# A change to a kernel

A Trainium2 kernel in raw Bass. Each change is traced through the code before it is run; then its result is given, and at the end why.

## The inputs

From the reference program:

~~~python
D_MODEL = 1024
BATCH = 1
SEQ = 256
DEPTH = 2
N_MIXERS = 2
N_RET_LAYERS = (DEPTH + 1) // 2
N_MLA_LAYERS = DEPTH // 2
DN_ALPHA = (2.0 * DEPTH) ** 0.25
DN_BETA = (8.0 * DEPTH) ** -0.25
LN_EPS = 1e-5
ROPE_BASE = 10000.0
RET_HEADS = 4
RET_DK = D_MODEL // RET_HEADS
RET_DV = 2 * RET_DK
RET_HK = RET_HEADS * RET_DK
RET_HV = RET_HEADS * RET_DV
RET_IN = 2 * RET_HK + 2 * RET_HV
RET_CHUNK = 128
MLA_HEADS = 8
MLA_NOPE = 128
MLA_ROPE = 64
MLA_VDIM = 128
MLA_Q_RANK = 384
MLA_KV_RANK = 256
MLA_IN = MLA_Q_RANK + MLA_KV_RANK + MLA_ROPE
MLA_QBLOCK = 128
PEER_HEADS = 8
PEER_NKEYS = 128
PEER_EXPERTS = PEER_NKEYS * PEER_NKEYS
PEER_DKEY = 256
PEER_HALF = PEER_DKEY // 2
PEER_TOPK = 16
PEER_TOKEN_BLOCK = 128
DEPTH_2 = 1
CHUNK = 64
QBLK = 128
MEM_LEN = 256
EPS = 1e-6
POOL_WIDTH = D_MODEL // 4
POOL_GROUPS = 4
POOL_GDIM = POOL_WIDTH // POOL_GROUPS
POOL_WINDOWS = (2, 4, 8, 16)
RWKV_WIDTH = D_MODEL // 4
RWKV_HEAD = 64
RWKV_HEADS = RWKV_WIDTH // RWKV_HEAD
def setup_inputs(seed=0):
    out = dict(first_inputs(seed))
    for name, value in second_inputs(seed + 1).items():
        if name != "x":
            out[name + "_2"] = value
    return out
def setup_inputs(seed=0):
    import zlib
    import numpy as np
    out = dict(_drawn_inputs(seed))
    spreads = {}
    factors = {'ret_gn_g': 8.0,
     'ret_gn_b': 7.889,
     'mla_q_norm': 8.0,
     'mla_kv_norm': 8.0,
     'mix_norm_g_2': 2.836,
     'pool_scale_2': 7.436,
     'rwkv_w2_2': 7.55,
     'rwkv_a0_2': 5.796,
     'rwkv_k_k_2': 6.921,
     'rwkv_k_a_2': 4.163,
     'rwkv_ln_w_2': 8.0,
     'rwkv_ln_b_2': 8.0,
     'diff_q_norm_2': 6.175,
     'diff_k_norm_2': 6.185,
     'diff_lk1_2': 4.37,
     'diff_lk2_2': 4.976,
     'diff_subln_2': 5.862,
     'xa_norm_g_2': 8.0,
     'mem_norm_g_2': 8.0,
     'xa_q_norm_2': 8.0,
     'xa_k_norm_2': 8.0,
     'ffn_norm_g_2': 12.47,
     'ffn_conv_b_2': 17.614}
    for name, (base, spread) in spreads.items():
        noise = np.random.default_rng([zlib.crc32(name.encode()), seed]).standard_normal(out[name].shape)
        drawn = base * np.exp(spread * noise) if base else spread * noise
        out[name] = __import__('jax').numpy.asarray(drawn.astype(out[name].dtype))
    for name, factor in factors.items():
        out[name] = (out[name] * factor).astype(out[name].dtype)
    return out
~~~

## The kernel

This version passes the check below. Parts that the changes do not touch are left out, as marked.

~~~python
from contextlib import ExitStack
import numpy as np
import concourse.bass as bass
from concourse import mybir
F32 = mybir.dt.float32
F32R = mybir.dt.float32r
I32 = mybir.dt.int32
U32 = mybir.dt.uint32
BF16 = mybir.dt.bfloat16
ALU = mybir.AluOpType
ACT = mybir.ActivationFunctionType
AX = mybir.AxisListType.X
P = 128
T = 256
TB = T // P
D = 1024
KD = D // P
BANK = 512
RING = 3
SPLIT = 3
SLOT = 1024
SB_AT = 16512
# ... lines 23 to 25 left out
RET_HEADS, RET_DK, RET_DV = 4, 256, 512
RET_HV = RET_HEADS * RET_DV
MLA_HEADS, NOPE, ROPE, VDIM = 8, 128, 64, 128
# ... lines 29 to 55 left out
BY_POOL = 48
EXP_AFTER = 42
TURN_AFTER = 44
# ... lines 59 to 65 stand in the diff
           "X3A", "X3B", "sc1", "T3A", "W3A", "T3B", "W3B", "pool2",
           "X4A", "X4B", "sc2", "T4A", "W4A", "T4B", "W4B", "AkV",
           "X5A", "X5B", "sc3", "W5A", "W5B", "AVA", "AVB", "QM", "pT", "st0", "st1", "st2", "y", "pv", "oT", "gT"]
VEC_TOLD = ["kk2", "zm_act", "zm", "L", "Lp", "lamsum", "rk", "btB", "qkvar", "qkinv", "ktB", "aoff0", "mabR", "T0", "makR", "k_n",
            "T1A", "T1B", "sm0", "T2A", "T2B", "mx0", "sm1", "T3A", "T3B", "mx1", "poolT", "sm2", "T4A", "T4B", "mx2", "comb0",
            "poolhT", "sm3", "T5A", "T5B", "mx3", "G1A", "comb1", "QM", "S0", "S1", "S2", "ovar", "o", "yvar", "diff", "gated", "rwkv"]
# ... lines 72 to 84 left out
    for phase in phases:
# ... lines 86 to 118 left out
def constants():
    out = {}
    out["c_ident"] = np.eye(P, dtype=np.float32)
    out["c_iota"] = np.tile(np.arange(P, dtype=np.float32), (P, 1))
# ... lines 123 to 140 left out
    before = np.tile(np.concatenate([s < t, s <= t], 1).astype(np.float32), (2, 1))
# ... lines 142 to 147 left out
def columns(x):
    def cols(v, p):
# ... lines 150 to 161 left out
def turned(x):
    u = np.asarray(x["peer_u"]).reshape(-1, NK, NK, KD, P)
    keys = np.asarray(x["peer_sub_keys"]).reshape(-1, 2, PH, NK, P)
    return {"u_turned": np.ascontiguousarray(u.transpose(0, 1, 4, 3, 2)),
            "keys_turned": np.ascontiguousarray(keys.transpose(0, 1, 4, 2, 3))}
class Count:
    def __init__(self, n=0):
        self.n = n
    def up(self, by=1):
        self.n = self.n + by
        return self.n
# ... lines 173 to 175 left out
    def next(self):
        return self.mark(self.step)
    def mark(self, sem, by=1):
        n = self.counts.setdefault(id(sem), Count())
        self.last = (sem, n.up(by))
        return sem, by
# ... lines 182 to 184 left out
class Banks:
    def __init__(self, served):
        self.served = served
        self.lent = {who: Count() for who in served}
        self.of = {}
    def lend(self, banks, who):
        n = self.lent[who].up()
        for b in banks:
            self.of[b] = (self.served[who], n)
        return self.served[who], n
class Steps:
    def __init__(self, sem, names):
        self.sem, self.names = sem, names
        self.at = {name: i + 1 for i, name in enumerate(names)}
    def of(self, name):
        return self.sem, self.at[name]
# ... lines 201 to 204 left out
class Memory:
    def __init__(self, base, start, size):
        self.base, self.at, self.end = base, start, start + size
    def take(self, *dims, parts=P):
        n = int(np.prod(dims))
        assert self.at + n <= self.end, ("SBUF", dims, self.at, self.end)
        v = self.base[0:parts, self.at:self.at + n]
        self.at += n
        if len(dims) == 1:
            return v
        names = "abcde"[:len(dims)]
        return v.rearrange(f"p ({' '.join(names)}) -> p {' '.join(names)}", **dict(zip(names, dims)))
# ... lines 217 to 219 left out
def build(nc, x, out, phases=PHASES):
    ctx = ExitStack()
    with ctx:
        def sem(name):
            return ctx.enter_context(nc.semaphore(name))
        ARENA = 32768
        LASTING = TB * D + 2 * P + RING * SLOT + 3072 + 4 * T + 640
# ... lines 227 to 229 left out
        ident = lasting.take(P)
        iota = lasting.take(P)
# ... lines 232 to 236 left out
        stats = lasting.take(4, 2, 6)
        mv = lasting.take(2, 2)
        var8 = lasting.take(8, 2)
        rstd = lasting.take(16)
        misc = lasting.take(512)
        norm_cols = misc[:, 128:128 + KD * (2 * 4 + 3)]
        rounded = nc.alloc_sbuf_tensor_at("rounded", [P, 2 * KD * T + 2 * SPLIT * SLOT], F32R,
                                          offset=SB_AT + 4 * (LASTING + ARENA))
        split_parts = Memory(rounded, 0, 2 * KD * T + 2 * SPLIT * SLOT)
        hT = split_parts.take(2, KD, T)
# ... lines 247 to 250 left out
        half_parts = Memory(halves, 0, 5120)
        ij_onehot = half_parts.take(2, 2, 4, P)
        gate_onehot = half_parts.take(2, 3, 4, P)
        hid = Memory(sb, pair_at + 2560, 768).take(3, T)
        full = Memory(sb, pair_at + 2560, 512).take(2, T)
        small = nc.alloc_sbuf_tensor_at("small", [P, 5 * T + P], BF16, offset=SB_AT + 4 * (pair_at + 3328))
        small_parts = Memory(small, 0, 5 * T + P)
        routes = small_parts.take(5, T)
        iota_half = small_parts.take(P)
        hid_back = Memory(sb, pair_at, 1024).take(4, T)
# ... lines 261 to 266 stand in the diff
        def ps(b0, n, parts=P):
            return psum[0:parts, b0:b0 + n, :].rearrange("p a b -> p (a b)")
        ring_loaded = [sem(f"ring_loaded{n}") for n in range(RING)]
        chunks_done = sem("chunks_done")
        psum_for_vec, psum_for_act = sem("psum_for_vec"), sem("psum_for_act")
        vec_served, act_served = sem("vec_served"), sem("act_served")
        vec_for_act, act_for_vec = sem("vec_for_act"), sem("act_for_vec")
        vec_for_pe, act_for_pe = sem("vec_for_pe"), sem("act_for_pe")
        vec_step, act_step, pool_step = sem("vec_step"), sem("act_step"), sem("pool_step")
        onehots_made, onehots_used = sem("onehots_made"), sem("onehots_used")
        gates_placed = sem("gates_placed")
        gelu_done, multiplied = sem("gelu_done"), sem("multiplied")
        hid_stored = [sem(f"hid_stored{n}") for n in range(3)]
        hid_loaded = [sem(f"hid_loaded{n}") for n in range(4)]
        weights_hi, weights_ready = sem("weights_hi"), sem("weights_ready")
# ... lines 282 to 287 stand in the diff
        pe_told, vec_told = Steps(mix_pe, PE_TOLD), Steps(mix_vec, VEC_TOLD)
        act_told, pool_told = Steps(mix_act, ACT_TOLD), Steps(mix_pool, POOL_TOLD)
        plan = weight_plan(phases)
        begin, end, n_chunks = {}, {}, 0
        for key, chunks in plan:
            begin[key] = n_chunks
            n_chunks += len(chunks)
            end[key] = n_chunks
        chunk_size = {begin[key] + i: (k, sum(w for _, w in runs))
                      for key, chunks in plan for i, (_, _, _, k, runs) in enumerate(chunks)}
        hi_count, tile_count, split_count, pool_count = {}, {}, {}, {}
        for key, chunks in plan:
# ... lines 300 to 309 left out
        def whole(name):
            a = x[name]
            dims = "abcdef"[:len(a.shape)]
            return a.rearrange(f"{' '.join(dims)} -> ({' '.join(dims)})")
        params, norms, gains, A = {}, {}, {}, {}
        def param(phase, dst, src):
            params.setdefault(phase, []).append((dst, src))
        def everywhere(ap, parts=P):
            return ap.partition_broadcast(parts)
# ... lines 319 to 322 left out
        for phase in phases:
            m = arena()
            a = A[phase] = {}
            if phase == "retention":
# ... lines 327 to 331 left out
                a["tmp"] = m.take(2, 4, T)
                a["gn"] = m.take(2, RET_HV)
                a["ahead"] = m.take(2, TB * T)
                a["cos"], a["sin"] = m.take(T), m.take(T)
# ... lines 336 to 346 stand in the diff
            if phase.startswith("peer"):
                l = int(phase[-1])
                a["G"] = m.take(NK, T)
                up = arena()
                up.take(2, D)
# ... lines 352 to 458 left out
            if phase == "cross":
# ... lines 460 to 464 left out
                param(phase, a["mem"], x["mem_2"][0].rearrange("(b p) d -> p b d", p=P))
                a["norm"] = a["v"]
                param(phase, a["norm"][:, 0, :], everywhere(x["mem_norm_g_2"][0]))
                param(phase, a["gain"][:, 0, :], everywhere(x["xa_k_norm_2"][0]))
                param(phase, a["gain"][:, 1, :], everywhere(x["xa_q_norm_2"][0]))
            if phase == "ffn":
                a["hn"], a["hid"] = m.take(TB, D), m.take(FF_TILES, T)
                a["conv"] = m.take(2, 4, T)
                a["taps_bias"] = m.take(4 * FF_TILES)
# ... lines 474 to 479 stand in the diff
        group_after = {}
        for g in range(GROUPS):
# ... lines 482 to 489 left out
        def _(sync):
# ... lines 491 to 497 left out
            def load(n, k, src):
                if n >= RING:
                    sync.wait_ge(*split_done(n - RING))
                cols = src.shape[-1] * (src.shape[1] if len(src.shape) == 3 else 1)
# ... lines 502 to 523 left out
            def mixer_params(count):
                if len(mixers_left) == len(params["mixers"]):
                    sync.wait_ge(phase_done, phases.index("mixers"))
                for dst, src in mixers_left[:count]:
                    sync.dma_start(dst, src).then_inc(params_loaded, 16)
# ... lines 529 to 558 left out
        loads, norm_loads, at, norms_at = {}, {}, 0, 0
        for phase in phases:
# ... lines 561 to 564 left out
        def _(gp):
            own = Last(pool_step)
            def done():
                gp.wait_ge(*own.last)
# ... lines 569 to 605 left out
            for phase in phases:
                if phase.startswith("peer"):
                    for n in range(begin[phase + "_u"], begin[phase + "_u"] + BY_POOL):
                        gp.wait_ge(tile_hi, tile_count[n])
                        gp.tensor_tensor(ring_lo[:, n % SPLIT, :], ring[:, n % RING, :], ring_hi[:, n % SPLIT, :].bitcast(F32),
                                         ALU.subtract).then_inc(pool_split, 1)
# ... lines 612 to 614 left out
        def _(pe):
            banks = Banks({"v": vec_served, "a": act_served})
            to_pe, act_to_pe = Count(), Count()
            def hold(bs):
                for who, served in banks.served.items():
                    owed = [banks.of[b][1] for b in bs if b in banks.of and banks.of[b][0] is served]
                    if owed:
                        pe.wait_ge(served, max(owed))
# ... lines 623 to 631 left out
            def panel(key, lhs, form, b0, tiles, fed=None, streamed=False, between=None):
                kk = end[key] - begin[key]
                for k in range(kk):
                    if between is not None:
                        between(k)
                    if fed is not None and k >= fed and k % 4 == 0:
                        pe.wait_ge(vec_for_pe, to_pe.up())
                    if streamed and k % 2 == 0:
                        pe.wait_ge(vec_for_pe, to_pe.up())
                    n = begin[key] + k
                    arrived(n)
                    w, act_ = parts(n), lhs(k)
                    todo = []
                    if form == "tokens":
                        for tb in range(TB):
                            for c in range(0, tiles, BANK):
                                todo.append((ps(b0 + 2 * tb + c // BANK, 1)[:, 0:min(BANK, tiles - c)],
                                             [v[:, tb * P:(tb + 1) * P] for v in act_],
                                             [v[:, c:min(c + BANK, tiles)] for v in w], True))
                    else:
                        for i in range(tiles):
                            todo.append((ps(b0 + i // 2, 1)[:, (i % 2) * T:(i % 2) * T + T],
                                         [v[:, i * P:(i + 1) * P] for v in w], act_, i % 2 == 0))
                    for i, (o, a, b, first) in enumerate(todo):
                        mm = passes(o, a, b, k == 0 and first, k == kk - 1)
                        if key in LAST_KEY and k == kk - 1 and i == len(todo) // 2 - 1:
                            mm.then_inc(psum_for_vec, 1)
                    mm.then_inc(chunks_done, 1)
            def transpose_in(src, n_k, k_rows=P, b0=0, who="vv"):
                per = BANK // T
                nb = n_k // per
                for k in range(n_k):
                    for tb in range(TB):
                        mm = pe.transpose(ps(b0 + k // per, 1, k_rows)[:, (k % per) * T + tb * P:(k % per) * T + (tb + 1) * P],
                                          src(k, tb), ident)
                    if k == n_k // 2 - 1:
                        mm.then_inc(psum_for_vec, 1)
                mm.then_inc(psum_for_act if who == "va" else psum_for_vec, 1)
                return [banks.lend(range(b0, b0 + nb // 2), "v"), banks.lend(range(b0 + nb // 2, b0 + nb), who[1])]
            def wait_all(tokens):
                for s, v in tokens:
                    pe.wait_ge(s, v)
            def stream_T(src, first=False):
# ... lines 675 to 681 stand in the diff
                        mm = pe.transpose(ps(k // 2, 1)[:, (k % 2) * T + tb * P:(k % 2) * T + (tb + 1) * P],
                                          src[:, tb, k * P:(k + 1) * P], ident)
                        if tb == TB - 1 and k % 2:
                            mm.then_inc(psum_for_vec, 1)
                            banks.lend([k // 2], "v")
            def split_of(v):
                return lambda k: (v[:, 0, k, :], v[:, 1, k, :])
            hk = split_of(hT)
# ... lines 690 to 696 stand in the diff
                        panel(f"ret_in{n}", hk, "features", b0, 8, streamed=(n == 0))
                    else:
                        panel(f"ret_in{n}", hk, "tokens", b0, 1024)
                    tok = banks.lend(range(b0, b0 + 4), who)
                    if n == 1:
                        rotated = tok
                    if n == 3:
                        v_ready = tok
                pe.wait_ge(*rotated)
                hold(range(4, 8))
                for hd in range(RET_HEADS):
                    for mb in range(TB):
                        for d in range(2):
                            mm = pe.matmul(ps(4 + hd, 1)[:, mb * T:(mb + 1) * T],
                                           a["kT"][:, 2 * hd + d, mb * P:(mb + 1) * P], a["qT"][:, 2 * hd + d, :],
# ... lines 712 to 736 stand in the diff
                q = [banks.lend(range(4, 8), "v")]
                hold(range(4))
                panel(f"{phase}_q1", hk, "features", 0, 8)
                later = [banks.lend([0, 1], "v"), banks.lend([2, 3], "a")]
# ... lines 741 to 754 left out
                def hidden(i):
# ... lines 756 to 766 left out
                    mm.then_inc(chunks_done, 1)
                def turn_routes():
                    pe.wait_ge(vec_for_pe, to_pe.up())
# ... lines 770 to 774 left out
                    mm.then_inc(psum_for_vec, 1)
# ... lines 776 to 816 left out
            def pe_mla(a):
# ... lines 818 to 830 left out
                toks = []
# ... lines 832 to 900 left out
            def pe_mixers(a):
# ... lines 902 to 913 left out
                def turned(b0, src, parts_=P):
                    for u in range(PU):
                        mm = pe.transpose(ps(b0 + u // 4, 1, parts_)[:, (u % 4) * P:(u % 4 + 1) * P], src(u), ident)
                    return mm
# ... lines 918 to 1175 left out
        def _(vec):
            own = Last(vec_step)
            psum_v, from_act = Count(), Count()
            def done():
                vec.wait_ge(*own.last)
# ... lines 1181 to 1187 left out
            def split_to(end_):
                while n_split.n < min(end_, n_chunks):
                    n = n_split.n
                    if n in pool_count:
                        n_split.up()
                        continue
                    k, wide = chunk_size[n]
                    if n in tile_count:
                        vec.wait_ge(tile_hi, tile_count[n])
                        lower(n % RING, n % SPLIT, split_count[n], k, wide)
                    else:
                        vec.wait_ge(ring_loaded[n % RING], 16 * (n // RING + 1))
                        if n >= SPLIT:
                            vec.wait_ge(chunks_done, n - SPLIT + 1)
                        round_to(ring_hi[0:k, n % SPLIT, 0:wide], ring[0:k, n % RING, 0:wide]).then_inc(chunk_hi, 1)
                        vec.wait_ge(chunk_hi, hi_count[n])
                        lower(n % RING, n % SPLIT, split_count[n], k, wide)
                    n_split.up()
            def more(k, key):
                split_to(min(n_split.n + k, end[key] + SPLIT))
# ... lines 1208 to 1243 left out
            def ln_stream(key, b0, phase, after):
                norm, (g, b) = A[phase]["norm"], gains[phase]
                for tb in ln_moments(key, b0):
                    vec.tensor_scalar(h[:, tb, :], h[:, tb, :], mv[:, tb, 0:1], rstd[:, tb:tb + 1],
                                      ALU.subtract, ALU.mult).then_inc(*own.mark(vec_for_pe))
                take_columns(FIRST_KEY[after], g, b)
                vec.wait_ge(norm_loaded, norm_loads[phase])
                for i, op in enumerate((ALU.mult, ALU.add)):
                    for tb in range(TB):
                        vec.tensor_tensor(h[:, tb, :], h[:, tb, :], norm[:, i, :], op).then_inc(
                            *(own.mark(phase_done) if i and tb else own.next()))
                        more(1, FIRST_KEY[after])
                    done()
            def ln_whole(key, b0, phase):
                norm = A[phase]["norm"]
                vec.wait_ge(norm_loaded, norm_loads[phase])
                for tb in ln_moments(key, b0):
                    vec.scalar_tensor_tensor(h[:, tb, :], h[:, tb, :], mv[:, tb, 0:1], norm[:, 0, :],
                                             ALU.subtract, ALU.mult).then_inc(*own.next())
# ... lines 1263 to 1266 left out
            def take_columns(ahead, g=None, b=None):
                for i in range(KD // 2):
                    from_psum()
                    for k in range(2 * i, 2 * i + 2):
# ... lines 1271 to 1277 left out
                        op.then_inc(*(served() if k % 2 else own.next()))
# ... lines 1279 to 1282 left out
                    vec.tensor_tensor(lo, full, hi.bitcast(F32), ALU.subtract).then_inc(*own.mark(vec_for_pe))
# ... lines 1284 to 1286 left out
            def take_turned(dst, b0):
                vec.wait_ge(psum_for_vec, psum_v.up())
                vec.tensor_copy(dst.rearrange("p a b -> p (a b)"), ps(b0, 2)).then_inc(*own.mark(vec_served))
            def take_split(hi, lo, b0, nb, wide=None):
                hi, lo = (v.rearrange("p a b -> p (a b)") for v in (hi, lo))
                src = ps(b0, nb)[:, 0:wide or nb * BANK]
                round_to(hi, src).then_inc(*own.next())
                done()
                vec.tensor_tensor(lo, src, hi.bitcast(F32), ALU.subtract).then_inc(*own.mark(vec_served))
                done()
            def feed(key, src, first=0):
                for k in range(first, end[key] - begin[key], 4):
                    if k >= KD:
                        split_to(begin[key] + k - 4 + SPLIT)
                        vec.wait_ge(chunks_done, begin[key] + k - 4)
                    w = min(4, end[key] - begin[key] - k)
                    hi, lo = (hT[:, i, k % KD:k % KD + w, :] for i in range(2))
                    round_to(hi, src[:, k:k + w, :]).then_inc(*own.next())
                    done()
                    vec.tensor_tensor(lo, src[:, k:k + w, :], hi.bitcast(F32), ALU.subtract).then_inc(*own.mark(vec_for_pe))
                    done()
            def take_matrix(dst, b0=0):
                for i in range(2):
                    vec.wait_ge(psum_for_vec, psum_v.up())
                    take_split(dst[:, 0, 4 * i:4 * i + 4, :], dst[:, 1, 4 * i:4 * i + 4, :], b0 + 2 * i, 2)
            def reduced(dst, ang, turn, quarter):
# ... lines 1313 to 1323 left out
                    vec.tensor_scalar(dst, dst, float(np.pi / 2), None, ALU.add).then_inc(*own.next())
                    done()
# ... lines 1326 to 1349 stand in the diff
                    panel_done(f"ret_in{w}")
                    src = ps(b0, 4).rearrange("p (h two t) -> p h two t", two=2, t=T)
                    to = dst.rearrange("p (h two) t -> p h two t", two=2)
                    x1, x2 = src[:, :, 0, :], src[:, :, 1, :]
# ... lines 1354 to 1404 stand in the diff
                        vec.bn_stats(stats[:, 2 * tb + c, 0, :], src[:, tb, c * BANK:(c + 1) * BANK]).then_inc(*own.next())
                done()
                for tb in range(TB):
                    vec.bn_aggr(mv[:, tb, :], stats[:, 2 * tb:2 * tb + 2, 0, :]).then_inc(*own.next())
                done()
                r = rstd[:, 0:TB]
# ... lines 1411 to 1419 left out
                for tb in range(TB):
                    vec.tensor_scalar(dst[:, tb, :], dst[:, tb, :], rstd[:, tb:tb + 1], None, ALU.mult).then_inc(
                        *(own.mark(vec_for_pe) if tb == TB - 1 else own.next()))
                done()
            def rms_blocks(src, dst):
# ... lines 1425 to 1430 left out
                for tb in range(TB):
                    inverse_root(tb)
                    vec.tensor_scalar(dst[:, tb, :], src[:, tb, :], rstd[:, tb:tb + 1], None, ALU.mult).then_inc(*own.mark(vec_for_pe))
            def add_stream(key, b0):
# ... lines 1435 to 1441 left out
                if key != "down":
                    vec.tensor_copy(misc[:, 511:512], iota[:, 0:1]).then_inc(*own.mark(phase_done))
                    done()
            def softmax(src, p, top, total, last):
# ... lines 1446 to 1448 left out
                vec.tensor_tensor(rows_, src, bcast(top, 2, T), ALU.subtract).then_inc(*own.mark(vec_for_act))
# ... lines 1450 to 1456 left out
            def served():
                return own.mark(vec_served)
            def from_psum():
                vec.wait_ge(psum_for_vec, psum_v.up())
# ... lines 1461 to 1466 left out
            def vec_mla(a, phase):
                half = ROPE // 2
                vec.wait_ge(params_loaded, loads[phase])
                vec.tensor_copy(a["pos"], a["posi"].bitcast(I32)).then_inc(*own.next())
                done()
                for tb in range(TB):
                    vec.tensor_scalar(a["ang"][:, tb, :], a["freq"], a["pos"][:, tb:tb + 1], None, ALU.mult).then_inc(*own.next())
# ... lines 1474 to 1531 left out
            def vec_mixers(a):
                cols, zm, z = a["cols"], a["zm"], a["z"]
# ... lines 1534 to 1608 left out
                for w, dst in enumerate(quadrants(a["btB"])):
                    half = slice(w * C, (w + 1) * C)
# ... lines 1611 to 1622 left out
                for w, dst in enumerate(quadrants(a["ktB"])):
                    half = slice(w * C, (w + 1) * C)
                    vec.tensor_tensor(dst, u3(a["kx"])[half], u3(a["Pi"])[half], ALU.mult).then_inc(*(tell("ktB") if w else own.next()))
                more(1, "pool_in")
                def masked(dsts, b0, w, mask, name):
                    for i, dst in enumerate(dsts):
                        half = slice(i * C, (i + 1) * C)
# ... lines 1630 to 1715 left out
                for w in range(2):
                    half = slice(w * C, (w + 1) * C)
# ... lines 1718 to 1768 left out
            def vec_cross(a, phase):
# ... lines 1770 to 1773 left out
                def head_norm(key, b0, dst, gain):
                    panel_done(key)
                    ahead = {"xa_wk_2": "xa_wv_2"}.get(key, key)
# ... lines 1777 to 1802 left out
            def vec_ffn(a):
                vec.wait_ge(params_loaded, loads["ffn"])
                for n in range(6):
                    b0, w = 4 * ((n + 1) % 2), min(4, FF_TILES - 4 * n)
                    panel_done(f"up{n}")
                    ahead = f"up{min(n + 1, 5)}"
# ... lines 1809 to 1829 left out
            def vec_peer(a, phase):
# ... lines 1831 to 1890 left out
                vec.tensor_tensor(gate, gate, bcast(den, 2, TOPK), ALU.mult).then_inc(*own.mark(vec_for_pe))
# ... lines 1892 to 1894 left out
                def take_routes():
                    rest = a["rest"]
                    vec.wait_ge(psum_for_vec, psum_v.up())
# ... lines 1898 to 1902 left out
                    vec.tensor_tensor(rest[:, 0, :], g, routes[:, 2, :], ALU.subtract).then_inc(*own.mark(vec_served))
# ... lines 1904 to 1906 left out
                    vec.tensor_tensor(rest[:, 1, :], rest[:, 0, :], routes[:, 3, :], ALU.subtract).then_inc(*own.next())
# ... lines 1908 to 1922 left out
                def weigh(i):
                    vec.wait_ge(weights_hi, d0 + i + 1)
                    vec.tensor_tensor(tile_w[:, i % 3, 1, :], G[:, i, :], tile_w[:, i % 3, 0, :].bitcast(F32),
                                      ALU.subtract).then_inc(*own.mark(weights_ready))
# ... lines 1927 to 1941 left out
                own.last = (chunk_split, split_count[first_v + NK - 1])
                if phase == "peer0":
# ... lines 1944 to 1950 stand in the diff
                if phase in ("mixers", "ffn"):
                    rms_blocks(h, A[phase]["hn"])
                    take_columns(FIRST_KEY[phase], norm_col({"mixers": "mix_norm_g_2", "ffn": "ffn_norm_g_2"}[phase], 0))
                if phase == "retention":
# ... lines 1955 to 1966 left out
        def _(act):
            own = Last(act_step)
# ... lines 1969 to 1984 stand in the diff
                for dst, src in norms.get(phase, []):
                    act.dma_start(dst, src).then_inc(norm_loaded, 16)
                for dst, src in params.get(phase, []):
                    act.dma_start(dst, src).then_inc(params_loaded, 16)
# ... lines 1989 to 1991 left out
            def root(v):
                act.wait_ge(vec_for_act, from_vec.up())
                act.activation(v, v, ACT.Sqrt).then_inc(*own.mark(act_for_vec))
            def roots():
                for tb in range(TB):
# ... lines 1997 to 2020 stand in the diff
                act.activation(v, v, func, **kw).then_inc(*own.mark(act_for_vec))
            def tell_vec():
                done()
                act.activation(misc[:, 508:509], iota[:, 0:1], ACT.Copy).then_inc(*own.mark(act_for_vec))
# ... lines 2025 to 2028 left out
            def act_mla(a):
# ... lines 2030 to 2033 left out
                for key, dst in (("mla_uq", "qnT"), ("mla_ukv", "knT")):
                    for n in range(2):
                        act.wait_ge(chunks_done, end[f"{key}{n}"])
# ... lines 2037 to 2044 left out
            def act_mixers(a):
# ... lines 2046 to 2062 left out
                def slots(n, b0, dst, name):
                    hi_to(end[f"slots{n}"] + 2)
                    act.wait_ge(chunks_done, end[f"slots{n}"])
# ... lines 2066 to 2075 left out
                act.wait_ge(params_loaded, loads["mixers"])
                from_pe("lora")
                for w, (dst, name) in enumerate((("sg", "lw"), ("a", "a"))):
                    for hb in range(2):
                        act.activation(a[dst][:, hb, :], ps(4 + w, 1)[:, hb * T:(hb + 1) * T], ACT.Sigmoid,
                                       bias=a["cols"][:, w, hb:hb + 1]).then_inc(*(tell(name) if hb else own.next()))
# ... lines 2082 to 2180 left out
            def act_cross(a):
# ... lines 2182 to 2184 left out
                act.wait_ge(chunks_done, end["xa_wv_2"])
# ... lines 2186 to 2195 left out
            def act_peer(a, phase):
                first_u, first_v = begin[phase + "_u"], begin[phase + "_v"]
                d0, base, G = experts_before[phase], gates_before[phase], a["G"]
                def round_tile(n):
                    act.wait_ge(ring_loaded[n % RING], 16 * (n // RING + 1))
                    act.wait_ge(chunks_done, n - SPLIT + 1)
                    act.activation(ring_hi[:, n % SPLIT, :], ring[:, n % RING, :], ACT.Copy).then_inc(tile_hi, 1)
# ... lines 2203 to 2210 left out
                def hidden(i):
                    if i >= 3:
                        act.wait_ge(hid_stored[i % 3], stored_by(d0, i - 3))
                    act.wait_ge(chunks_done, first_u + i + 1)
                    act.activation(hid[:, i % 3, :], ps(HIDDEN_BANKS[i % 4], 1)[:, 0:T], ACT.Gelu).then_inc(gelu_done, 1)
                def weigh(i):
                    act.wait_ge(multiplied, d0 + i + 1)
                    if i >= 3:
                        act.wait_ge(chunks_done, first_v + i - 2)
                    act.activation(tile_w[:, i % 3, 0, :], G[:, i, :], ACT.Copy).then_inc(weights_hi, 1)
                act.wait_ge(chunks_done, end[phase + "_q1"])
# ... lines 2222 to 2229 left out
                for i in range(2 * NK):
# ... lines 2231 to 2238 left out
                    if 0 <= i + 3 - NK < NK:
                        weigh(i + 3 - NK)
# ... lines 2241 to 2246 stand in the diff
            for n, phase in enumerate(phases):
                if n:
                    act.wait_ge(phase_done, n)
                if not phase.startswith("peer"):
                    if phase in ("mixers", "ffn"):
# ... lines 2252 to 2259 stand in the diff
                    act_mla(A[phase])
                if phase == "mixers":
# ... lines 2262 to 2284 left out
~~~

## The check

Each version is built for the chip and then run in the instruction-level simulator with its race detector on. The run must end, and the outputs must be finite and agree with the reference within bounds. A version can fail by a data race, a semaphore race, a deadlock, NaN or inf, wrong values, a read of memory that it has not written, or a refusal by the build. The simulator fills memory that was never written with NaN and refuses most reads of bytes that still belong to an earlier tile.

## Change 1, to the kernel above

~~~diff
--- before.py
+++ after.py
@@ -59,7 +59,8 @@
 FIRST_GROUP = 47
 HIDDEN_BANKS = (6, 7, 2, 3)
 STORE_LAG = 6
-BY_ACT = ("slots0", "slots1", "slots2", "slots3", "diff_v", "pool_in", "mix_out")
+BY_ACT = ("ret_in0", "ret_in1", "ret_in2", "ret_in3", "ret_in4", "ret_in5", "ret_out",
+          "slots0", "slots1", "slots2", "slots3", "diff_v", "pool_in", "mix_out")
 PE_TOLD = ["kksum", "lora", "gate", "vT", "qksum", "MA", "A0T", "bT", "MK", "kb",
            "X1A", "X1B", "kT", "T1A", "W1A", "T1B", "W1B", "aT",
            "X2A", "X2B", "sc0", "T2A", "W2A", "T2B", "W2B", "poold",
@@ -261,6 +262,8 @@
         weights = nc.alloc_sbuf_tensor_at("weights", [P, 3 * 2 * T], F32R, offset=SB_AT + 4 * (pair_at + 1024))
         tile_w = Memory(weights, 0, 3 * 2 * T).take(3, 2, T)
         hidden_kept = [nc.dram_tensor(f"hidden{l}", (NK, P, T), F32, kind="Internal").ap() for l in range(2)]
+        second = nc.alloc_sbuf_tensor_at("second", [P, 2 * KD * T], F32R, offset=SB_AT + 4 * LASTING)
+        hT2 = Memory(second, 0, 2 * KD * T).take(2, KD, T)
         def arena():
             return Memory(sb, LASTING, ARENA)
         psum = ctx.enter_context(nc.psum_tensor("psum", [P, 8, BANK], F32))
@@ -282,6 +285,7 @@
         chunk_hi, tile_hi, chunk_split, pool_split = sem("chunk_hi"), sem("tile_hi"), sem("chunk_split"), sem("pool_split")
         keys_loaded = sem("keys_loaded")
         alibi_loaded, norm_loaded = sem("alibi_loaded"), sem("norm_loaded")
+        x_loaded, early_loaded = sem("x_loaded"), sem("early_loaded")
         input_loaded, params_loaded, phase_done = sem("input_loaded"), sem("params_loaded"), sem("phase_done")
         stored, out_ready = sem("stored"), sem("out_ready")
         mix_pe, mix_vec, mix_act, mix_pool = sem("mix_pe"), sem("mix_vec"), sem("mix_act"), sem("mix_pool")
@@ -336,11 +340,8 @@
                 a["posi"], a["ang"], a["turn"] = m.take(T), m.take(T), m.take(T)
                 a["lg"] = m.take(8)
                 a["freq"] = m.take(1)
-                a["yT"] = a["v"].rearrange("p a b -> p (a b)").rearrange("p (k t) -> p k t", t=T)
-                param(phase, a["posi"].bitcast(I32), everywhere(x["positions"][0]))
-                param(phase, a["freq"], x["c_ret_freq"])
-                param(phase, a["ahead"].rearrange("p a b -> p (a b)"), x["c_ahead"])
-                param(phase, a["lg"], everywhere(whole("ret_log1m_decay")))
+                early = [(a["posi"].bitcast(I32), everywhere(x["positions"][0])), (a["freq"], x["c_ret_freq"]),
+                         (a["lg"], everywhere(whole("ret_log1m_decay"))), (a["ahead"].rearrange("p a b -> p (a b)"), x["c_ahead"])]
                 param(phase, a["gn"][:, 0, :], everywhere(x["ret_gn_g"][0]))
                 param(phase, a["gn"][:, 1, :], everywhere(x["ret_gn_b"][0]))
                 norm_params(phase, m.take(2, D), "ln_mix_g", "ln_mix_b", 0)
@@ -474,6 +475,7 @@
                 a["taps"] = a["taps_bias"][:, 0:3 * FF_TILES].rearrange("p (w t) -> p w t", w=3)
                 a["bias"] = a["taps_bias"][:, 3 * FF_TILES:]
                 param(phase, a["taps_bias"], x["conv_cols"])
+        silu_done = {}
         gates_before, experts_before, peers_before = {}, {}, {}
         for n, phase in enumerate(p for p in phases if p.startswith("peer")):
             gates_before[phase], experts_before[phase], peers_before[phase] = n * GROUPS, n * NK, n
@@ -675,7 +677,7 @@
                 hold(range(4))
                 for tb in range(TB):
                     if first:
-                        pe.wait_ge(input_loaded, 80)
+                        pe.wait_ge(x_loaded, 48)
                     else:
                         pe.wait_ge(vec_for_pe, to_pe.up())
                     for k in range(KD):
@@ -690,7 +692,7 @@
             def four_by_four(k):
                 return hk(k % KD)
             def pe_retention(a):
-                for n, who in enumerate("vvaaaa"):
+                for n, who in enumerate("vvaa"):
                     b0 = 4 * ((n + 1) % 2)
                     hold(range(b0, b0 + 4))
                     if n < 2:
@@ -712,25 +714,39 @@
                                            start=(mb == 0 and d == 0), stop=(d == 1), skip_group_check=True)
                 mm.then_inc(psum_for_vec, 1)
                 decayed = banks.lend(range(4, 8), "v")
-                pe.wait_ge(*decayed)
-                pe.wait_ge(*v_ready)
-                for tb in range(TB):
-                    b0 = 4 * tb
-                    hold(range(b0, b0 + 4))
+                def heads(tb):
+                    hold(range(4, 8))
                     for hd in range(RET_HEADS):
                         for mb in range(TB):
-                            mm = pe.matmul(ps(b0 + hd, 1), a["s"][:, hd, mb, tb * P:(tb + 1) * P],
+                            mm = pe.matmul(ps(4 + hd, 1), a["s"][:, hd, mb, tb * P:(tb + 1) * P],
                                            a["v"][:, mb, hd * BANK:(hd + 1) * BANK], start=(mb == 0), stop=(mb == 1))
                     mm.then_inc(psum_for_vec, 1)
-                    gated = banks.lend(range(b0, b0 + 4), "v")
-                pe.wait_ge(*gated)
-                toks = []
-                for half in range(2):
-                    toks += transpose_in(lambda k, tb: a["y"][:, tb, (8 * half + k) * P:(8 * half + k + 1) * P], 8, b0=4 * half)
-                wait_all(toks)
+                    banks.lend(range(4, 8), "v")
+                def first_heads(k):
+                    if k == 2:
+                        pe.wait_ge(*decayed)
+                        pe.wait_ge(*v_ready)
+                        heads(0)
+                def turn_half(half, b0):
+                    pe.wait_ge(vec_for_pe, to_pe.up())
+                    hold(range(b0, b0 + 4))
+                    transpose_in(lambda k, tb: a["y"][:, tb, (8 * half + k) * P:(8 * half + k + 1) * P], 8, b0=b0)
+                def first_half(k):
+                    if k == 6:
+                        turn_half(0, 4)
+                def second_half(k):
+                    if k == 5:
+                        turn_half(1, 0)
                 hold(range(4))
-                panel("ret_out", four_by_four, "tokens", 0, D, fed=8)
-                banks.lend(range(4), "v")
+                panel("ret_in4", hk, "tokens", 0, 1024, between=first_heads)
+                silu_done[0] = banks.lend(range(4), "a")
+                heads(1)
+                hold(range(4))
+                panel("ret_in5", hk, "tokens", 0, 1024, between=first_half)
+                silu_done[1] = banks.lend(range(4), "a")
+                hold(range(4, 8))
+                panel("ret_out", lambda k: split_of(hT2 if k < KD else hT)(k % KD), "tokens", 4, D, fed=0, between=second_half)
+                banks.lend(range(4, 8), "v")
             def pe_peer(phase, a):
                 hold(range(4, 8))
                 panel(f"{phase}_q0", hk, "features", 4, 8, streamed=True)
@@ -1326,24 +1342,29 @@
                 vec.tensor_scalar(dst, dst, PI_IN, -PI_IN, ALU.min, ALU.max).then_inc(*own.next())
                 done()
             def vec_retention(a, phase):
-                split_to(2)
-                vec.wait_ge(params_loaded, loads[phase])
+                vec.wait_ge(early_loaded, 64)
                 vec.tensor_copy(a["ang"], a["posi"].bitcast(I32)).then_inc(*own.next())
                 done()
                 vec.tensor_scalar(a["ang"], a["ang"], a["freq"], None, ALU.mult).then_inc(*own.next())
                 done()
                 reduced(a["cos"], a["ang"], a["turn"], True)
+                more(1, "ret_in1")
                 reduced(a["sin"], a["ang"], a["turn"], False)
                 vec.tensor_copy(a["turn"], a["ang"]).then_inc(*own.mark(vec_for_act))
+                more(1, "ret_in1")
                 vec.wait_ge(act_for_vec, from_act.up())
                 for hd in range(RET_HEADS):
                     vec.tensor_scalar(a["decay"][:, hd, :], a["ahead"][:, 0, :], a["lg"][:, hd:hd + 1], None,
                                       ALU.mult).then_inc(*own.next())
+                more(1, "ret_in1")
                 done()
                 for hd in range(RET_HEADS):
                     vec.scalar_tensor_tensor(a["decay"][:, hd, :], a["ahead"][:, 1, :], a["lg"][:, 4 + hd:5 + hd],
                                              a["decay"][:, hd, :], ALU.mult, ALU.add).then_inc(
                         *(own.mark(vec_for_act) if hd == RET_HEADS - 1 else own.next()))
+                    if hd == 1:
+                        more(1, "ret_in1")
+                split_to(end["ret_in0"] + 1)
                 vec.wait_ge(act_for_vec, from_act.up())
                 cos, sin = bcast(a["cos"], 1, RET_HEADS), bcast(a["sin"], 1, RET_HEADS)
                 for w, (dst, b0) in enumerate(((a["qT"], 4), (a["kT"], 0))):
@@ -1354,51 +1375,72 @@
                     t1, t2 = a["tmp"][:, 0], a["tmp"][:, 1]
                     vec.tensor_tensor(t1, x1, cos, ALU.mult).then_inc(*own.next())
                     vec.tensor_tensor(t2, x2, sin, ALU.mult).then_inc(*own.next())
+                    more(1, "ret_in5")
                     done()
                     vec.tensor_tensor(to[:, :, 0, :], t1, t2, ALU.subtract).then_inc(*own.next())
                     done()
                     vec.tensor_tensor(t1, x1, sin, ALU.mult).then_inc(*own.next())
+                    more(1, "ret_in5")
                     vec.tensor_tensor(t2, x2, cos, ALU.mult).then_inc(*own.next())
                     done()
                     vec.tensor_tensor(to[:, :, 1, :], t1, t2, ALU.add).then_inc(*own.mark(vec_served))
-                    done()
-                split_to(end["ret_in5"] + SPLIT)
-                vec.wait_ge(psum_for_vec, psum_v.up())
+                    more(1, "ret_in5")
+                    done()
+                split_to(end["ret_in3"] + SPLIT)
+                from_psum()
                 vec.scalar_tensor_tensor(a["s"].rearrange("p a b c -> p (a b c)"), ps(4, 4), RET_DK ** -0.5,
                                          a["decay"].rearrange("p a b -> p (a b)"), ALU.mult, ALU.mult).then_inc(*own.mark(vec_served))
-                for tb in range(TB):
-                    vec.wait_ge(psum_for_vec, psum_v.up())
+                vec.wait_ge(params_loaded, loads[phase])
+                vec.wait_ge(input_loaded, 32)
+                heads = [slice(hd * BANK, (hd + 1) * BANK) for hd in range(RET_HEADS)]
+                def normed(tb):
+                    from_psum()
                     for hd in range(RET_HEADS):
-                        vec.bn_stats(stats[:, hd, 0, :], ps(4 * tb + hd, 1)).then_inc(*own.next())
+                        vec.bn_stats(stats[:, hd, 0, :], ps(4 + hd, 1)).then_inc(*own.next())
                     done()
                     for hd in range(RET_HEADS):
                         vec.bn_aggr(var8[:, 4 * tb + hd, :], stats[:, hd, 0, :]).then_inc(*own.next())
                     done()
                     r = rstd[:, 4 * tb:4 * tb + 4]
                     vec.tensor_scalar(r, var8[:, 4 * tb:4 * tb + 4, 1], LN_EPS, None, ALU.add).then_inc(*own.mark(vec_for_act))
-                    heads = [slice(hd * BANK, (hd + 1) * BANK) for hd in range(RET_HEADS)]
+                    more(1, "ret_in5")
                     for hd, s in enumerate(heads):
-                        vec.scalar_tensor_tensor(a["y"][:, tb, s], ps(4 * tb + hd, 1), var8[:, 4 * tb + hd, 0:1], a["gn"][:, 0, s],
-                                                 ALU.subtract, ALU.mult).then_inc(*own.next())
+                        vec.scalar_tensor_tensor(a["y"][:, tb, s], ps(4 + hd, 1), var8[:, 4 * tb + hd, 0:1], a["gn"][:, 0, s],
+                                                 ALU.subtract, ALU.mult).then_inc(*(own.mark(vec_served) if hd == 3 else own.next()))
+                    more(1, "ret_in5")
                     vec.wait_ge(act_for_vec, from_act.up())
                     vec.reciprocal(r, r).then_inc(*own.next())
                     done()
                     for hd, s in enumerate(heads):
                         vec.scalar_tensor_tensor(a["y"][:, tb, s], a["y"][:, tb, s], r[:, hd:hd + 1], a["gn"][:, 1, s],
                                                  ALU.mult, ALU.add).then_inc(*own.next())
-                    done()
-                    y = a["y"][:, tb, :]
-                    vec.tensor_tensor(y, y, a["g"][:, tb, :], ALU.mult).then_inc(*own.mark(vec_served))
-                    done()
-                for i in range(4):
-                    from_psum()
-                    if i < 2:
-                        take_split(hT[:, 0, 4 * i:4 * i + 4, :], hT[:, 1, 4 * i:4 * i + 4, :], 2 * i, 2)
-                    else:
-                        vec.tensor_copy(a["yT"][:, 4 * i:4 * i + 4, :].rearrange("p a b -> p (a b)"), ps(2 * i, 2)).then_inc(*served())
-                done()
-                feed("ret_out", a["yT"], KD)
-                ln_stream("ret_out", 0, phase, "peer0")
+                    more(1, "ret_in5")
+                    done()
+                def gated(half, ahead):
+                    cols = slice(1024 * half, 1024 * (half + 1))
+                    vec.wait_ge(*silu_done[half])
+                    for tb in range(TB):
+                        y = a["y"][:, tb, cols]
+                        vec.tensor_tensor(y, y, a["g"][:, tb, cols], ALU.mult).then_inc(*(own.mark(vec_for_pe) if tb else own.next()))
+                        more(1, ahead)
+                def turned(dst, b0):
+                    for i in range(2):
+                        from_psum()
+                        take_split(dst[:, 0, 4 * i:4 * i + 4, :], dst[:, 1, 4 * i:4 * i + 4, :], b0 + 2 * i, 2)
+                        vec.tensor_copy(a["tmp"][:, 0, 0, 0:1], a["freq"]).then_inc(*own.mark(vec_for_pe))
+                        more(1, "ret_out")
+                more(2, "ret_in5")
+                normed(0)
+                split_to(end["ret_in4"] + 1)
+                normed(1)
+                gated(0, "ret_in5")
+                split_to(begin["ret_in5"] + 7)
+                turned(hT2, 4)
+                split_to(end["ret_in5"] + SPLIT)
+                gated(1, "ret_out")
+                split_to(begin["ret_out"] + 6)
+                turned(hT, 0)
+                ln_stream("ret_out", 4, phase, "peer0")
             def rms_stream(src, dst, gain, loaded):
                 for tb in range(TB):
                     for c in range(2):
@@ -1944,7 +1986,6 @@
                     ln_stream(phase + "_v", 0, phase, "mla")
                 else:
                     ln_whole(phase + "_v", 0, phase)
-            vec.wait_ge(input_loaded, 80)
             for n, phase in enumerate(phases):
                 if phase == "retention":
                     take_columns("ret_in0")
@@ -1969,16 +2010,20 @@
             psum_a, from_vec = Count(), Count()
             def done():
                 act.wait_ge(*own.last)
-            for dst, src in [(h[:, tb, :], x["x"][0, tb * P:(tb + 1) * P, :]) for tb in range(TB)] \
-                    + [(ident, x["c_ident"]), (iota, x["c_iota"]), (norm_cols, x["norm_cols"])]:
+            for dst, src in [(h[:, tb, :], x["x"][0, tb * P:(tb + 1) * P, :]) for tb in range(TB)] + [(ident, x["c_ident"])]:
+                act.dma_start(dst, src).then_inc(x_loaded, 16)
+            for dst, src in early:
+                act.dma_start(dst, src).then_inc(early_loaded, 16)
+            for dst, src in [(iota, x["c_iota"]), (norm_cols, x["norm_cols"])]:
                 act.dma_start(dst, src).then_inc(input_loaded, 16)
-            ahead = Count(begin["slots0"])
+            ahead = Count()
             def hi_to(end_):
                 while ahead.n < end_:
                     n = ahead.n
                     k, wide = chunk_size[n]
                     act.wait_ge(ring_loaded[n % RING], 16 * (n // RING + 1))
-                    act.wait_ge(chunks_done, n - SPLIT + 1)
+                    if n >= SPLIT:
+                        act.wait_ge(chunks_done, n - SPLIT + 1)
                     act.activation(ring_hi[0:k, n % SPLIT, 0:wide], ring[0:k, n % RING, 0:wide], ACT.Copy).then_inc(tile_hi, 1)
                     ahead.up()
             def load_params(phase):
@@ -1997,24 +2042,34 @@
                     root(rstd[:, tb:tb + 1])
             def act_retention(a):
                 lg = a["lg"]
+                hi_to(SPLIT)
+                act.wait_ge(early_loaded, 64)
                 act.activation(lg, lg, ACT.Exp).then_inc(*own.next())
                 done()
                 act.activation(lg, lg, ACT.Ln, scale=-1.0, bias=1.0).then_inc(*own.mark(act_for_vec))
+                hi_to(SPLIT + 1)
                 act.wait_ge(vec_for_act, from_vec.up())
                 act.activation(a["cos"], a["cos"], ACT.Sin).then_inc(*own.next())
                 act.activation(a["sin"], a["sin"], ACT.Sin).then_inc(*own.next())
+                hi_to(SPLIT + 4)
                 act.wait_ge(vec_for_act, from_vec.up())
                 dec = a["decay"].rearrange("p a b -> p (a b)")
                 act.activation(dec, dec, ACT.Exp).then_inc(*own.mark(act_for_vec))
-                for n in range(4):
-                    b0 = 4 * ((n + 3) % 2)
-                    act.wait_ge(chunks_done, end[f"ret_in{n + 2}"])
+                for n, b0 in enumerate((4, 0, 0, 0)):
+                    key = f"ret_in{n + 2}"
+                    if n == 2:
+                        hi_to(begin[key] + 6)
+                        root(rstd[:, 0:4])
+                    if n == 3:
+                        hi_to(begin[key] + 4)
+                        root(rstd[:, 4:8])
+                    hi_to(end[key] + 2)
+                    act.wait_ge(chunks_done, end[key])
                     dst = (a["v"], a["g"])[n // 2][:, :, (n % 2) * 1024:(n % 2 + 1) * 1024]
                     for tb in range(TB):
                         i = act.activation(dst[:, tb, :], ps(b0 + 2 * tb, 2), ACT.Copy if n < 2 else ACT.Silu)
                         i.then_inc(*(own.mark(act_served) if tb else own.next()))
-                root(rstd[:, 0:4])
-                root(rstd[:, 4:8])
+                hi_to(end["ret_out"])
                 roots()
             def in_place(v, func, **kw):
                 act.wait_ge(vec_for_act, from_vec.up())
@@ -2241,6 +2296,7 @@
                     if i == NK + 24:
                         act.wait_ge(weights_ready, d0 + 8)
                         load_params(phase)
+                ahead.n = end[phase + "_v"]
                 if phase == "peer1":
                     hi_to(begin["slots0"] + SPLIT - 1)
                 roots()
@@ -2252,8 +2308,6 @@
                         roots()
                     if phase != "mixers":
                         load_params(phase)
-                    if phase == "retention":
-                        act.wait_ge(params_loaded, loads[phase])
                 if phase == "retention":
                     act_retention(A[phase])
                 if phase == "mla":
~~~

### Trace

1. Hunks in order.
- `BY_ACT` gains ret_in0..5 and ret_out.
- `second`/`hT2` is an F32R view of 4096 words at the arena start.
- Semaphores `x_loaded` and `early_loaded` are added.
- The dict `silu_done` is added.
- `stream_T` waits `x_loaded` 48.
- PE retention: ret_in4/5 use banks 0-3, heads and first-half transposes 4-7, second-half transposes 0-3, ret_out 4-7.
- Vector retention is regrouped with `more`, `normed`, `gated` and `turned`. The start wait on `input_loaded` 80 goes.
- ACT: loads are split over three semaphores, `ahead` starts at 0, `hi_to` calls are interleaved, `ahead.n` is set after each peer phase, and a `params_loaded` wait is removed.

2. Load counts. `x_loaded`: two x blocks plus ident, 3*16 = 48. `early_loaded`: 4*16 = 64. `input_loaded`: 2*16 = 32. Each wait asks for the full sum, and the Trainium skill's DMA page says only the full increment shows that data has landed. Vector no longer waits for h directly; PE waits 48 before its transposes and vector follows through `psum_for_vec`. lg, freq, posi and ahead are read after the 64 on both engines. gn is read after `params_loaded`, norm after `norm_loaded`, and iota and norm_cols come later than vector's wait for 32.

3. Chunk numbers. With 1024-wide slots and K = 128, each ret_in has 8 chunks (0..47) and ret_out has 16 (48..63). Does `n >= SPLIT` drop a needed wait? Chunks 0, 1, 2 write ring_hi slots 0, 1, 2 for the first time, so nothing is overwritten. Chunk 3 waits `chunks_done` 1, which covers slot 0. The lower half is written after `tile_hi`, so that wait carries over to ring_lo.

4. Is there a cycle at the start? ACT: `hi_to(3)`, the lg work, `hi_to(4)` (needs chunk 0 done), then the `vec_for_act` wait. Vector does `more(1)` before the mark on `turn`. If `take_columns` leaves n_split = m, that `more` needs `tile_hi` m+1, and 4 is available. m = 3 or less is safe; m = 4 would lock. The lines of `take_columns` that advance splitting are left out. With m = 3, four `more` calls reach 7, exactly `hi_to(SPLIT + 4)`; its last trip, n = 6, waits `chunks_done` 4, and chunk 3 was split by the first `more`. The printed lines show no cycle.

5. ret_in0..3. `split_to(9)` needs `tile_hi` 9; after the exp mark ACT runs `hi_to(26)`, whose n = 25 needs `chunks_done` 23, inside ret_in2. The rotate of ret_in0 serves banks 4-7 for ret_in2; that of ret_in1 serves 0-3 for ret_in3. `split_to(35)`: chunk 34 needs `chunks_done` 32, the end of ret_in3. ACT copies ret_in3 first and then reaches n = 34 under `hi_to(38)`. That resolves.

6. ret_in4. Scores use 4-7 after ACT served ret_in2. At k = 2 (chunks 32 and 33 done), `heads(0)` waits `decayed` and `v_ready`, then holds 4-7. ACT's `hi_to(38)`, n = 37, needs `chunks_done` 35, so PE must pass chunk 34, already split. ACT then sits in `root`. Vector: `more(2)` gives 37, `normed(0)` marks `vec_for_act`, then `more` to 38, within the available tiles. The second `more` needs tile 39, after root, whose input is already marked. The third gives 40.

7. `heads(1)` follows ret_in4 and holds 4-7 until the hd == 3 write of `normed(0)` marks `vec_served`; the later y passes do not touch PSUM. Vector's `split_to(41)` needs `chunks_done` 38. ACT silus ret_in4, then `hi_to(44)`, n = 43, needs `chunks_done` 41: chunk 40 needs banks 0-3, which that silu has just served. `normed(1)` marks before its `more` calls reach 42, 43 and 44, and root is reached in time.

8. ret_in5. `gated(0)` waits act_served 3 and goes to 46, then `split_to(47)`. PE at k = 6 takes the first-half transposes into 4-7 with chunks 40..45 done. `turned(hT2, 4)` gets two `psum_for_vec` and its `more` calls give 48 and 49, tiles from `hi_to(50)` needing at most 47 done. Chunk 46 is split before the transpose and chunk 47 after the first piece, so no piece waits on the wrong side. `split_to(51)` needs `chunks_done` 48 and `tile_hi` 51, which comes once ACT has done silu and entered `hi_to(64)`.

9. ret_out. PE consumes `vec_for_pe` as T0, k=0, k=4, T1 (at k=5), k=8, k=12. Vector produces gated(0), hT2 twice, gated(1), hT twice: the same order and count. T1 needs chunks 48..52 done, and `split_to(54)` covers these plus chunk 53. `gated(1)` reaches 53 needing `chunks_done` 50, available since PE starts ret_out on hT2 alone. After `turned` the count is 56; the former code entered `ln_stream` at 59 of 64, so its unseen part must split the rest, and ACT supplies them through `hi_to(end["ret_out"])`.

10. Does writing hT race ret_in5's reads? The write follows T1's `psum_for_vec`, issued after all of ret_in5. PE matmuls complete in program order, as the TensorE page states. ret_out for k < 8 reads hT2, so hT is free.

11. What lies under hT2? The first takes of the retention arena are left out; a["qT"] and a["kT"] have exactly 2048+2048 words, matching 4096. Both are last read by the score matmuls, before T0. If it were v instead, `heads(1)` also precedes T0. The marker copy in `turned` writes tmp, whose last use is the rotate. It comes after `take_split`'s `done()`, so its `vec_for_pe` increment follows both halves.

12. PSUM conflicts: ACT silu on 0-3 overlaps heads(1) and vector on 4-7; T1 writes 0-3 after `hold` on silu 4, while ret_out accumulates in 4-7. Banks are disjoint, so no first_mm clears another group's bits. `lend` counts agree: act_served 1..4, and each `take_split` marks one v token.

13. `y` in `gated`: only tb = 1 marks `vec_for_pe`. The Trainium skill describes VectorE's queue as strict FIFO, and tb = 0 precedes it. `silu_done` is filled by the PE block before the vector block is traced.

14. `ahead.n = end[phase + "_v"]`: peer tiles raise `tile_hi` themselves, so skipping them is right. For peer1 the old start was `begin["slots0"]`. Were other chunks in between, the former `hi_to(begin["slots0"] + SPLIT - 1)` would wait for mixer matmuls before `roots()` and hang, so the values coincide. mla has no BY_ACT keys and no `hi_to` is visible there.

15. Forecast: no certain fault is found. The riskiest points are the starting split count (step 4), which fits `hi_to(SPLIT + 1)` if three chunks were split, and the hT2 overlay, closed by `turn_half` following the scores and heads(1). A hidden fourth split would give a deadlock. A pass is the likelier outcome.

Verdict before the run: it passes the check (chance of passing: 77 in 100).

### Result

The version passed the check. It also gave the right result on a Trainium2 chip.

## Why change 1 passed

A near version deadlocked:

~~~text
DeadlockException: Deadlock detected!
simulate(): machine quiescent with 58 timeline(s) still parked — deadlock:
  core 0 I-21018: parked on SemWait { wait: SyncWait { sync_type: semaphore, id: 130, ant_name: Some("tile_hi"), wait_mode: sem_ge_imm, wait_value: Some(7), wait_reg: None }, receive_overhead_ns: 7 }
  core 0 I-26199: parked on SemWait { wait: SyncWait { sync_type: semaphore, id: 108, ant_name: Some("vec_for_act"), wait_mode: sem_ge_imm, wait_value: Some(2), wait_reg: None }, receive_overhead_ns: 8 }
[cut]
~~~

From that version to this one:

~~~diff
--- before.py
+++ after.py
@@ -2052,5 +2052,5 @@
                 act.activation(a["cos"], a["cos"], ACT.Sin).then_inc(*own.next())
                 act.activation(a["sin"], a["sin"], ACT.Sin).then_inc(*own.next())
-                hi_to(SPLIT + 3)
+                hi_to(SPLIT + 4)
                 act.wait_ge(vec_for_act, from_vec.up())
                 dec = a["decay"].rearrange("p a b -> p (a b)")
~~~

The tightest place is the hand-over between ACT's rounding and the vector engine's splitting before the decay `Exp`. The vector engine calls `more(1, "ret_in1")` four times before its second `vec_for_act` increment. For a BY_ACT chunk n, each call waits for `tile_hi` to reach n + 1. If three chunks are already split, those waits are 4, 5, 6 and 7. ACT can supply 7 only by rounding chunk 6 before it stops at `act.wait_ge(vec_for_act, from_vec.up())` for the second time, and `hi_to(SPLIT + 4)` = `hi_to(7)` does so.

The near version had `hi_to(SPLIT + 3)`, which ends at 6. Its message shows one wait on `tile_hi` at 7 and another on `vec_for_act` at 2. The message does not name the engines; by the code they are the vector engine and ACT. Each wait sits ahead of the increment that the other needs.

Chunk 6 itself closes no new cycle. Its rounding waits for `chunks_done` 4, which is chunks 0 to 3, and chunk 3 is split by the first `more`, before the `turn` mark. The deciding rule comes from the code: increments that come after a blocking wait on an in-order engine cannot satisfy it. The message confirms it. The result reports the version correct on the chip as well.

The trace in hindsight. The forecast was right. Step 4 decided it: with three chunks split, "four `more` calls reach 7, exactly `hi_to(SPLIT + 4)`", and the near version's wait for 7 fits that count. Starting from two, the four calls would end at 6 and this stop would not arise; from four, this version would have locked. 

The split count after `take_columns` rested on left-out lines and is now pinned. Step 9 left the split from 56 to 64 to unprinted lines of `ln_moments`, which `ln_stream` runs. Step 11 guessed what lies under `hT2`. Step 14 inferred that peer1's end equals `begin["slots0"]`. The pass settles that these did no damage in the run, but does not show the arena layout.

To carry over. When rounding and splitting are interleaved with other work on two in-order engines, count the chunks each wait needs before the mark that releases the other engine, starting from the split count at entry. The supplier must reach that count before its own blocking wait.
